# A change to a kernel

A Trainium2 kernel in Tile. Each change is traced through the code before it is run; then its result is given, and at the end why.

## The inputs

From the reference program:

~~~python
D_MODEL = 1024
BATCH = 1
SEQ = 2048
DEPTH = 1
PLE_DIM = 256
RW_HEADS = 8
RW_HEAD = 64
RW_DIM = RW_HEADS * RW_HEAD
RW_DECAY_LORA = 64
RW_A_LORA = 64
RW_GATE_LORA = 128
RW_GN_EPS = 64e-5
HG_HEADS = 4
HG_EXPAND = 128
HG_HEAD_V = 128
HG_KDIM = HG_HEADS * HG_EXPAND
HG_VDIM = HG_HEADS * HG_HEAD_V
HG_CHUNK = 64
N_BRANCH = 2
C_R = 0
C_K = C_R + RW_DIM
C_V = C_K + RW_DIM
C_WD = C_V + RW_DIM
C_AD = C_WD + RW_DECAY_LORA
C_GD = C_AD + RW_A_LORA
C_RW_END = C_GD + RW_GATE_LORA
C_Q = C_RW_END
C_F = C_Q + HG_KDIM
C_I = C_F + HG_KDIM
C_OG = C_I + HG_VDIM
C_GATE = C_OG + HG_VDIM
N_IN = C_GATE + N_BRANCH * D_MODEL
RW_COLS = C_RW_END
N_GROUPS = 4
EXPERTS_PER_GROUP = 8
N_EXPERTS = N_GROUPS * EXPERTS_PER_GROUP
TOP_K = 2
D_EXPERT = 512
MOE_BLOCK = 128
LN_EPS = 1e-5
RMS_EPS = 1e-6
DEEPNORM_ALPHA = (2 * DEPTH) ** 0.25
DEEPNORM_BETA = (8 * DEPTH) ** -0.25
kernel_name = 'hybrid_rwkv7_hgrn2_hmoe_deepnorm'
_first_inputs = setup_inputs
~~~

The reference program's inputs, by name, type and shape:

~~~text
x: float32 [1, 2048, 1024]
p: float32 [1, 1, 2048, 256]
w_in: float32 [1, 1024, 5888]
rw_mu: float32 [1, 1792]
rw_w0: float32 [1, 512]
rw_w_up: float32 [1, 64, 512]
rw_a0: float32 [1, 512]
rw_a_up: float32 [1, 64, 512]
rw_g_up: float32 [1, 128, 512]
rw_k_k: float32 [1, 512]
rw_k_a: float32 [1, 512]
rw_r_k: float32 [1, 8, 64]
rw_gn_w: float32 [1, 512]
rw_gn_b: float32 [1, 512]
w_a_out: float32 [1, 512, 1024]
hg_lb_logits: float32 [2, 512]
hg_norm_w: float32 [1, 512]
w_b_out: float32 [1, 512, 1024]
w_o: float32 [1, 1024, 1024]
ln1_g: float32 [1, 1024]
ln1_b: float32 [1, 1024]
router_g_w: float32 [1, 1024, 4]
router_g_b: float32 [1, 4]
router_e_w: float32 [1, 1024, 32]
router_e_b: float32 [1, 32]
w1: float32 [1, 32, 1024, 512]
w3: float32 [1, 32, 1024, 512]
w2: float32 [1, 32, 512, 1024]
ln2_g: float32 [1, 1024]
ln2_b: float32 [1, 1024]
w_pe: float32 [1, 256, 1024]
w_pg: float32 [1, 1024, 1024]
~~~

## The kernel

This version passes the check below. Parts that the changes do not touch are left out, as marked.

~~~python
import math
from contextlib import ExitStack, nullcontext
import concourse.bass as bass
import concourse.tile as tile
from concourse import mybir
from concourse.bass import ds
from concourse._compat import with_exitstack
from concourse.masks import make_identity
F32 = mybir.dt.float32
F32R = mybir.dt.float32r
BF16 = mybir.dt.bfloat16
I32 = mybir.dt.int32
U32 = mybir.dt.uint32
U8 = mybir.dt.uint8
AF = mybir.ActivationFunctionType
ALU = mybir.AluOpType
AX = mybir.AxisListType
PSUM = bass.MemoryType.PSUM
DRAM = bass.MemoryType.DRAM
T = 2048
D = 1024
TB = 512
NB = T // TB
KB = D // 128
C0 = math.exp(-0.5)
ALPHA = 2.0 ** 0.25
LN_EPS = 1e-5
RMS_EPS = 1e-6
GN_EPS = 64e-5
NE = 32
DE = 512
TT = T // 128
NS = T + 128
CAPS = (192, 184, 176, 176) + (152,) * 4 + (144,) * 4 + (136,) * 4 + (128,) * 16
MAXOV = 64
NPE = 6
PRT = 6
YG = 6
ORDER = tuple(i // 2 if i % 2 == 0 else 16 + i // 2 for i in range(NE))
@with_exitstack
def hybrid_kernel(ctx, tc, x, p, w_in, rw_mu, rw_w0, rw_w_up, rw_a0, rw_a_up, rw_g_up, rw_k_k, rw_k_a,
# ... lines 42 to 46 left out
    V, S, G, PE = nc.vector, nc.scalar, nc.gpsimd, nc.tensor
    def pools(side="left"):
        st = ExitStack()
        def pool(name, space=None):
            return st.enter_context(tc.tile_pool(name=name, bufs=1, side=side, reuse_waits="tile",
                                                 **({} if space is None else {"space": space})))
        return st, pool
    def split(hi, lo, src, scale=None, pool=False):
        a = S.activation(hi, src, AF.Copy, **({} if scale is None else {"scale": scale}))
        if scale is None:
            v = (G if pool else V).tensor_tensor(lo, src, hi.bitcast(F32), op=ALU.subtract)
        else:
            v = V.scalar_tensor_tensor(lo, src, scale, hi.bitcast(F32), op0=ALU.mult, op1=ALU.subtract)
        return a.ins, v.ins
    def copy(eng, o, i):
        if eng == "S":
            S.activation(o, i, AF.Copy)
        else:
            (V if eng == "V" else G).tensor_copy(o, i)
# ... lines 66 to 80 left out
    def weave(streams):
        for _ in woven(streams):
            pass
    kp = ctx.enter_context(tc.tile_pool(name="kp", bufs=1))
    dr = ctx.enter_context(tc.tile_pool(name="dr", bufs=1, space=DRAM))
    ident = kp.tile([128, 128], F32, name="ident")
    make_identity(nc, ident)
    neghalf = kp.tile([128, 8], F32, name="neghalf")
    V.memset(neghalf, -0.5)
    ya_d, yb_d, gt_d = ([dr.tile([n, 128, TB], F32, name=f"{nm}_d{b}") for b in range(NB)]
# ... lines 91 to 93 left out
    x1_d = dr.tile([T, D], F32, name="x1_d")
    tokbuf = dr.tile([NE * NS, 2], I32, name="tokbuf")
    ybuf = dr.tile([2 * T + 127 * 64 + NS // 8, D], F32, name="ybuf")
    pe_d = dr.tile([T, D], F32, name="pe_d")
    ov_d = dr.tile([MAXOV, 2], I32, name="ov_d")
    def phase_a(pool, lpool):
# ... lines 100 to 104 left out
        GS, GSL = (4, 4, 4, 4), (4, 4, 4, 4)
        WI, WG, WC, WH, WN = 42.0, 12.0, 40.0, 32.0, 32.0
        YO, YG2, YL, YE = 1.6, 1.4, 3.0, 19.0
        UB, TMPB, WB, RW = 6, 4, 3, 1.0
        def ut(name):
            return t2k.tile([128, 512], F32, tag="u", bufs=UB, name=name)
        def tt(name, tag="t"):
            if tag == "t":
                return t2k.tile([128, 512], F32, tag="t", bufs=TMPB, name=name)
            return cl.tile([128, 512], F32, tag="c", bufs=2, name=name)
        def bank(tag, bufs, name):
            return (psl if tag == "ch" else ps).tile([128, 512], F32, tag=tag, bufs=2, name=name)
        wp = pool("wp")
        def x_load(b, i, hf, al=ut):
            xr = al(f"xr{b}_{i}_{hf}")
            t0 = b * TB + 128 * i
            nc.sync.dma_start(xr, x[0, t0:t0 + 128, 512 * hf:512 * hf + 512])
            return xr
        def w_load(ct, u, name):
            raw = wp.tile([128, 4, 128], F32, tag="wraw", bufs=WB, name=f"{name}r{u}")
            nc.sync.dma_start(raw, w_in[0, 512 * u:512 * u + 512, 128 * ct:128 * ct + 128].rearrange("(k q) c -> q k c", q=128))
            return raw
        wpre = []
        def wtile(ct, name):
            res = []
            for u in range(2):
                raw = wpre.pop(0) if wpre else w_load(ct, u, name)
                hi = wp.tile([128, 4, 128], F32R, tag="whi", bufs=WB, name=f"{name}h{u}")
                lo = wp.tile([128, 4, 128], F32R, tag="wlo", bufs=WB, name=f"{name}l{u}")
                split(hi, lo, raw)
                res.append((hi, lo))
            return res
        xp = pool("xp")
        xlast = []
        def load_x(b, xh, xl, tags):
            for hf in range(2):
                xr = [xpre.pop(0) for i in range(TB // 128)]
                for k in range(4):
                    kk = 4 * hf + k
                    pt = bank(tags[kk % len(tags)], 2, f"px{b}_{hf}_{k}")
                    for i in range(TB // 128):
                        PE.transpose(pt[:, 128 * i:128 * i + 128], xr[i][:, k * 128:(k + 1) * 128], ident)
                    for t_, c in ((xh, "h"), (xl, "l")):
                        t_.append(xp.tile([128, TB], F32R, tag=f"x{c}{kk}", name=f"x{c}{b}_{kk}"))
                    xlast[:] = split(xh[kk], xl[kk], pt)
                    yield 0.5
# ... lines 151 to 154 left out
        for _ in range(4):
            next(g)
        wsplit = wtile(12, "w0_12")
        for _ in g:
# ... lines 159 to 162 left out
        def vec(src, n, name):
            t = (cl if name == "gnw" else cp).tile([128, n], F32, name=name)
            nc.sync.dma_start(t, src.rearrange("(a q) -> q a", q=128))
            return t
        mu = vec(rw_mu[0], 14, "mu")
        omu = cp.tile([128, 14], F32, name="omu")
# ... lines 169 to 174 left out
        nkk = cp.tile([128, 4], F32, name="nkkv")
# ... lines 176 to 178 left out
        okah = cp.tile([128, 4], F32, name="okah")
# ... lines 180 to 187 left out
        plb = cp.tile([128, 4], F32, name="plb")
# ... lines 189 to 196 left out
        lb = cp.tile([128, 4], F32, name="lb")
        V.tensor_tensor(lb, lg0, lg1, op=ALU.mult)
        hlb = cp.tile([128, 4], F32, name="hlb")
        V.tensor_scalar(hlb, lb, -0.5, 0.5, op0=ALU.mult, op1=ALU.add)
        nhlb = cp.tile([128, 4], F32, name="nhlb")
        V.tensor_scalar(nhlb, hlb, -1.0, None, op0=ALU.mult)
        V.tensor_tensor(plb, lb, hlb, op=ALU.add)
        wua_h = cp.tile([128, 512], F32R, name="wua_h")
        wua_l = cp.tile([128, 512], F32R, name="wua_l")
        gu_h = cl.tile([128, 512], F32R, name="gu_h")
        gu_l = cl.tile([128, 512], F32R, name="gu_l")
# ... lines 208 to 215 left out
        def zt(shape, name):
            t = (cl if name[:2] in ("Sb", "ST") else rw).tile(shape, F32, name=name)
            G.memset(t, 0.0)
            return t
        carry = zt([128, 14], "carry")
        ev = pool("ev")
        def mm3(o, w, xs, hook=None):
            n = len(w) * 4
            for i in range(n):
                wh, wl = w[i // 4]
                xh, xl = xs[0][i], xs[1][i]
                PE.matmul(o, wh[:, i % 4, :], xh, start=(i == 0), stop=False)
                PE.matmul(o, wh[:, i % 4, :], xl, start=False, stop=False)
                PE.matmul(o, wl[:, i % 4, :], xh, start=False, stop=(i == n - 1))
                if hook is not None:
                    next(hook)
        done = set()
        HAU = [(h, a, u) for h in range(2) for a in range(2) for u in range(2)]
        def rows(half, h):
            return slice(64 * half + 32 * h, 64 * half + 32 * h + 32)
        def turned2(dst, src, g4):
            for h in range(2):
                r = slice(64 * h, 64 * h + 64)
                for u in range(2):
                    i_ = src[r, 4 * g4 + u:4 * g4 + 4:2, :].rearrange("q c (a t) -> q c a t", a=2)
                    yield (dst[r].rearrange("q c (a x t) -> q c a x t", a=2, x=2)[:, u::2, :, h, :],
                           i_[:, :, ::-1, :] if u else i_)
        c3 = lambda t_: t_.rearrange("q (c t) -> q c t", c=8)
        def block(b):
            t0 = b * TB
            bt = {}
            def proj(ct, hook=None):
                w = wtile(ct, f"w{b}_{ct}") if b or ct != 12 else wsplit
                pp = bank("pp", 2, f"pp{b}_{ct}")
                mm3(pp, w, (bt["xh"], bt["xl"]), hook)
                return pp
            def shifted(ct):
                pp = proj(ct)
                m = t2k.tile([128, 520], F32, tag="m", bufs=1, name=f"m{b}_{ct}")
                S.activation(m[:, 1:513], pp, AF.Copy, scale=mu[:, ct:ct + 1])
                G.tensor_copy(m[:, 0:1], carry[:, ct:ct + 1])
                u = ut(f"u{b}_{ct}")
                V.scalar_tensor_tensor(u, pp, omu[:, ct:ct + 1], m[:, 0:512], op0=ALU.mult, op1=ALU.add)
                G.tensor_copy(carry[:, ct:ct + 1], m[:, 512:513])
                return u
            def prep():
                if b == 0:
                    bt["xh"], bt["xl"] = x0
                lh = bt["lh"] = ev.tile([128, 512], F32R, tag="lh", name=f"lh{b}")
                ll = bt["ll"] = ev.tile([128, 512], F32R, tag="ll", name=f"ll{b}")
                gh = bt["gh"] = cl.tile([128, 512], F32R, tag="gh", bufs=2, name=f"gh{b}")
                gl = bt["gl"] = cl.tile([128, 512], F32R, tag="gl", bufs=2, name=f"gl{b}")
# ... lines 268 to 276 left out
            def lora(wh, wl, ah, al, r, hp, name, tag="rw"):
                o = bank(tag, 2, name)
                c = slice(128 * hp, 128 * hp + 128)
                PE.matmul(o, wh[r, c], ah[r], start=True, stop=False)
                PE.matmul(o, wh[r, c], al[r], start=False, stop=False)
                PE.matmul(o, wl[r, c], ah[r], start=False, stop=True)
                return o
            def rstd_bcast(sq, ones, n, eps, opm, name, tag):
# ... lines 285 to 287 left out
                sm = cl.tile([128, 8], F32, tag="sm", bufs=4, name=name + "s")
                V.tensor_scalar(sm, pr[:, 0:8], eps, None, op0=opm)
                rs = cl.tile([128, 8], F32, tag="sm", bufs=4, name=name + "r")
# ... lines 291 to 300 left out
            def s1a(hp, ukv, st):
                n = f"{b}_{hp}"
                r_, k_, v_ = ukv
                RI = RIs[hp % 2]
# ... lines 305 to 319 left out
                wc = cl.tile([128, 8], F32, tag="wc", bufs=3, name="wc" + n)
# ... lines 321 to 346 left out
                bv = cl.tile([128, 512], F32, tag="bv", bufs=3, name="bv" + n)
# ... lines 348 to 351 left out
            def g1(hp, st):
# ... lines 353 to 367 left out
                Lsc = st["L", hp] = dr.tile([4, 8, 32, 32], F32, tag="Lsc", bufs=2, name="Lsc" + n)
# ... lines 369 to 372 left out
            def inv(hp, st):
                n = f"{b}_{hp}"
                Lsc = st["L", hp]
                Msc = dr.tile([4, 8, 32, 32], F32, tag="Msc", bufs=2, name="Msc" + n)
                Lt = ev.tile([128, 32, 32], F32, tag="LX", bufs=1, name="Lt" + n)
# ... lines 378 to 381 left out
                M = ev.tile([128, 8, 32], F32, tag="M", bufs=1, name="M" + n)
# ... lines 383 to 388 left out
                for j in range(30, -1, -1):
                    r0 = j // 4
                    pr = ev.tile([128, 8, 32], F32, tag="pr", bufs=1, name=f"pr{n}_{j}")
# ... lines 392 to 404 left out
            def g2(hp, st):
                n = f"{b}_{hp}"
                at, v_, wc, bv = st[hp]
                RI = RIs[hp % 2]
                st["YH"] = YH = ev.tile([128, 8, 2, 128], F32, tag="YH", bufs=1, name="YH" + n)
                Vb = cl.tile([128, 8, 128], F32, tag="Vb", bufs=2, name="Vb" + n)
# ... lines 411 to 454 left out
            def ops(hp, st):
                n = f"{b}_{hp}"
                wc, bv, Vb = st[hp]
                RI = RIs[hp % 2]
                YH = st["YH"]
                GP = cl.tile([128, 8, 128], F32, tag="GP", bufs=1, name="GP" + n)
                HK = cl.tile([128, 8, 128], F32, tag="HK", bufs=1, name="HK" + n)
# ... lines 462 to 464 left out
                def four(g4, lhs, rhs, name):
                    o = bank("rw", 3, name + n + f"_{g4}")
                    for j in range(4):
                        PE.matmul(o[:, 128 * j:128 * j + 128], lhs(4 * g4 + j), rhs(4 * g4 + j), start=True, stop=True)
                    return o
                gs = (slice(0, 4), slice(4, 8))
                Y = YH[:, :, 0, :]
# ... lines 472 to 495 left out
            def chain(hp, st):
                wc, bv, Vb, GP, HK = st[hp]
                n = f"{b}_{hp}"
                y = cl.tile([128, 512], F32, tag="y", bufs=1, name="y" + n)
# ... lines 500 to 523 left out
            def hgrn(h, hook=None):
                n = f"{b}_{h}"
                ht = lambda name: t2k.tile([128, 512], F32, tag="h", bufs=5, name=name)
                c4 = lambda t_: t_.rearrange("q (c t) -> q c t", c=4)
                def turned(dst, src, *args, **kw):
                    S.activation(c4(dst)[:, 0::2, :], c4(src)[:, 0::2, :], *args, **kw)
                    S.activation(c4(dst)[:, 1::2, :], c4(src)[:, 1::2, ::-1], *args, **kw)
# ... lines 531 to 550 left out
                att = ev.tile([128, 4, 128], F32, tag="att", bufs=1, name="att" + n)
# ... lines 552 to 561 left out
                for lv in range(7):
# ... lines 563 to 569 left out
                    kc = ev.tile([128, 256], F32, tag="kc", bufs=2, name=f"kc{lv}" + n)
# ... lines 571 to 581 left out
                    Tn = ev.tile([128, 256 >> lv % 2], F32, tag=f"T{lv % 2}", bufs=1,
# ... lines 583 to 622 left out
            def gates(js):
                for j in js:
                    pp = proj(30 + j)
                    gt = ev.tile([128, 512], F32, tag="gt", bufs=2, name=f"gt{b}_{j}")
                    S.activation(gt, pp, AF.Tanh, scale=0.5)
                    nc.sync.dma_start(gt_d[b][j], gt)
                    yield 5.2
            def rkv3(hp, us):
                r_ = shifted(hp)
                yield 5.2
                k_ = shifted(4 + hp)
                yield 5.2
                v_ = shifted(8 + hp)
                us[hp] = (r_, k_, v_)
                yield 5.2
            def next_x():
                xpre.extend(x_load(b, i % 4, i // 4, ut if i < 5 else tt) for i in range(8))
                bt["xh"], bt["xl"] = [], []
                return load_x(b, bt["xh"], bt["xl"], ("hg", "pp"))
# ... lines 642 to 646 left out
        def seq(*gens):
            for g in gens:
                yield from g()
        blocks = [block(b) for b in range(nblk)]
        for _ in blocks[0]["prep"]():
            pass
        behind_x.close()
        onesbd = cp.tile([128, 128], F32, name="onesbd")
# ... lines 655 to 657 left out
        ones2 = cp.tile([128, 2], F32, name="ones2")
# ... lines 659 to 661 left out
        ones2n = cl.tile([128, 2], F32, name="ones2n")
        V.tensor_scalar(ones2n, ones2, 1.0 / 64.0, None, op0=ALU.mult)
        ones128 = cp.tile([128, 2], F32, name="ones128")
        V.memset(ones128, 1.0 / 128.0)
        cen = cp.tile([128, 128], F32, name="cen")
        V.scalar_tensor_tensor(cen, onesbd, -1.0 / 64.0, ident, op0=ALU.mult, op1=ALU.add)
        bc0 = cp.tile([128, 1], F32, name="bc0")
        V.memset(bc0, -C0 / 16.0)
        bc1 = cp.tile([128, 1], F32, name="bc1")
        V.memset(bc1, C0 / 16.0)
        strictP = cp.tile([128, 2, 64], F32, name="strictP")
        strictH = cp.tile([128, 2, 2, 64], F32, name="strictH")
        inclP = cp.tile([128, 2, 64], F32, name="inclP")
        inclT = cp.tile([128, 64], F32, name="inclT")
        hsel = cp.tile([128, 2], F32, name="hsel")
# ... lines 677 to 695 left out
        d1 = cp.tile([128, 8, 65], BF16, name="d1")
        V.memset(d1, 0.0)
        V.memset(d1[:, :, 0:1], 1.0)
        hm = cp.tile([128, 7, 128], U8, name="hm")
# ... lines 700 to 710 left out
        wz = rw.tile([128, 8, 65], F32, name="wz")
        wiz = rw.tile([128, 8, 65], F32, name="wiz")
        RIs = [rw.tile([128, 9, 64], F32, name=f"RI{i}") for i in range(2)]
        BKI = rw.tile([128, 8, 192], F32, name="BKI")
# ... lines 715 to 720 left out
        A3 = rw.tile([128, 8, 192], F32, name="A3")
# ... lines 722 to 726 left out
        Lak = rw.tile([128, 8, 128], F32, name="Lak")
        AN = rw.tile([128, 8, 128], F32, name="AN")
        MI = [zt([128, 4, 128], f"MI{a}") for a in range(2)]
        Sbd = zt([128, 128], "Sbd")
        ST = [zt([128, 128], f"ST{hp}") for hp in range(4)]
        HS = [zt([128, 128], f"HS{h}") for h in range(4)]
# ... lines 733 to 735 left out
        for n in range(4 * nblk):
# ... lines 737 to 754 left out
            elif not last:
                N = blocks[n // 4 + 1]
# ... lines 757 to 764 left out
        B = blocks[nblk - 1]
        weave([(B["ops"](3), 9.0), (B["gates"](range(j, 16)), 5.2 * (16 - j) + 0.1)])
        return B["chain"](3)
    def ln_rows(pl, s, n, bufs=2):
        stt = pl.tile([128, 2, 6], F32, tag="lst", bufs=bufs, name="lst" + n)
        for hf in range(2):
            V.bn_stats(stt[:, hf, :], s[:, 512 * hf:512 * hf + 512])
        mv = pl.tile([128, 2], F32, tag="lmv", bufs=bufs, name="lmv" + n)
        V.bn_aggr(mv, stt.rearrange("q a b -> q (a b)"))
        rs = pl.tile([128, 2], F32, tag="lrs", bufs=bufs, name="lrs" + n)
        V.tensor_scalar(rs[:, 1:2], mv[:, 1:2], LN_EPS, None, op0=ALU.add)
        G.tensor_tensor(rs[:, 0:1], rs[:, 1:2], neghalf[:, 0:1], op=ALU.pow)
        V.scalar_tensor_tensor(rs[:, 1:2], mv[:, 0:1], -1.0, rs[:, 0:1], op0=ALU.mult, op1=ALU.mult)
        return rs
    NT = 2
    PADW = 552
    PY, PY2, PW, PW2, PO = (), (), (1, 5, 9, 13), (), (0, 1, 2, 3, 4, 5, 6, 7)
    BT = 128 * NT
    def phase_b1(pool):
        ps = pool("psb1", PSUM)
        mp, wx, yp, bp, w0, w1_ = (pool(n_) for n_ in ("mg", "wabx", "yb", "b1", "wab0", "wab1"))
        wx.tile([128, PADW], F32, name="wpad")
        wab = []
        def load_w(c):
            t = (w0, w1_, wx, wx)[c].tile([128, KB, 256], F32, name=f"wab{c}")
            for u, src in enumerate((w_a_out, w_b_out)):
                nc.sync.dma_start(t[:, 4 * u:4 * u + 4, :],
                                  src[0, :, 256 * c:256 * c + 256].rearrange("(k q) c -> q k c", q=128))
            wab.append(t)
        def outp(b, res):
# ... lines 795 to 798 left out
            for k in range(8):
                src = (ya_d if k < 4 else yb_d)[BT * b // TB][k % 4]
                raw = yp.tile([128, BT], F32, tag="yr", bufs=3, name=f"yr{b}_{k}")
                nc.sync.dma_start(raw, src[:, t0:t0 + BT])
                h = yp.tile([128, BT], F32R, tag="yh", bufs=10, name=f"yh{b}_{k}")
                l = yp.tile([128, BT], F32R, tag="yl", bufs=10, name=f"yl{b}_{k}")
# ... lines 805 to 809 left out
            for d in range(KB):
                n = f"{b}_{d}"
                w = []
                for u in range(2):
                    h = bp.tile([128, 4, 128], F32R, tag="wh", bufs=3, name=f"wh{n}_{u}")
                    l = bp.tile([128, 4, 128], F32R, tag="wl", bufs=3, name=f"wl{n}_{u}")
# ... lines 816 to 818 left out
                gt = bp.tile([128, 2, BT], F32, tag="gt", bufs=3, name="gt" + n)
                nc.sync.dma_start(gt, gt_d[BT * b // TB].rearrange("(u d) q t -> d q u t", u=2)[d][:, :, t0:t0 + BT])
                pp = ps.tile([128, 2, BT], F32, tag="pp", bufs=2, name="pp" + n)
# ... lines 822 to 829 left out
                mh = mp.tile([128, BT], F32R, tag="mh", bufs=11, name="mh" + n)
                ml = mp.tile([128, BT], F32R, tag="ml", bufs=11, name="ml" + n)
# ... lines 832 to 835 left out
    def phase_b2(pool, outp, mg, last):
# ... lines 837 to 840 left out
        rgw = wb.tile([128, KB, 4 + NE], F32, name="rgw")
        rgb = wb.tile([128, 4 + NE], F32, name="rgb")
        g1 = wb.tile([128, D], F32, name="g1")
        b1 = wb.tile([128, D], F32, name="b1")
        woh, wol = [], []
        for k in reversed(range(KB)):
            woh.insert(0, wb.tile([128, D], F32R, name=f"woh{k}"))
            wol.insert(0, wb.tile([128, D], F32R, name=f"wol{k}"))
        with tc.high_priority():
            for k in range(KB):
                raw = sp.tile([128, D], F32, tag="s", bufs=3, name=f"wo{k}")
                nc.sync.dma_start(raw, w_o[0, 128 * k:128 * k + 128, :])
                split(woh[k], wol[k], raw, pool=k in PO)
        zf = bp.tile([128, D], F32, tag="xr", bufs=2, name="zf")
# ... lines 855 to 866 left out
        def small_(shape, name, dt=F32):
            return bp.tile(shape, dt, tag="sm" + name, bufs=1, name="sm" + name)
        def first(d, io, oh, name, small):
            shp = list(d.shape)
            m = shp[-1]
            cand = small(shp, name + "c")
            V.scalar_tensor_tensor(cand, d, 0.0, io[:, None, :].to_broadcast(shp), op0=ALU.is_equal, op1=ALU.mult)
            mi = small(shp[:-1], name + "m")
            V.tensor_reduce(mi, cand, axis=AX.X, op=ALU.min)
            V.tensor_tensor(oh, io[:, None, :].to_broadcast(shp), mi.unsqueeze(2).to_broadcast(shp), op=ALU.is_equal)
        def route(b, lg, i0=0, NT=NT):
# ... lines 878 to 924 left out
            pr = ps.tile([128, NT, 2, NE], F32, tag="lg", bufs=1, name=f"pr{b}_{i0}")
# ... lines 926 to 936 left out
            sl = bp.tile([128, NT, 2], I32, tag=f"sli{NT}", bufs=2, name=f"sli{b}_{i0}")
# ... lines 938 to 946 left out
        def fin(b, mg):
            lg = bp.tile([128, NT, 4 + NE], F32, tag="lgs", bufs=2, name=f"lgs{b}")
            for i in range(NT):
                n = f"{b}_{i}"
                r0 = b * BT + 128 * i
                xr = bp.tile([128, D], F32, tag="xr", bufs=2, name="xr" + n)
                nc.sync.dma_start(xr, x[0, r0:r0 + 128, :])
                s = sp.tile([128, D], F32, tag="s", bufs=3, name="s" + n)
                for hf in range(2):
                    cs = slice(512 * hf, 512 * hf + 512)
                    po = ps.tile([128, 512], F32, tag="po", bufs=2, name=f"po{n}_{hf}")
# ... lines 958 to 965 left out
                    V.scalar_tensor_tensor(s[:, cs], xr[:, cs], ALPHA, po, op0=ALU.mult, op1=ALU.add)
                rs = ln_rows(bp, s, n)
                for cs in ((slice(0, 512), slice(512, D)) if r0 + 128 == T else (slice(0, D),)):
                    S.activation(s[:, cs], s[:, cs], AF.Identity, scale=rs[:, 0:1], bias=rs[:, 1:2])
                    V.tensor_tensor(s[:, cs], s[:, cs], g1[:, cs], op=ALU.mult)
                    V.tensor_tensor(s[:, cs], s[:, cs], b1[:, cs], op=ALU.add)
                nc.sync.dma_start(x1_d[r0:r0 + 128, :], s)
                if "xf" in dbg:
                    nc.sync.dma_start(dbg["xf"][r0:r0 + 128, :], s)
                yield 0.5
                xT = bp.tile([128, KB, 128], F32, tag="xT", bufs=2, name="xT" + n)
                for hf in range(2):
                    pt = ps.tile([128, 4, 128], F32, tag="tr", bufs=2, name=f"tr{n}_{hf}")
                    for k in range(4):
                        c = 128 * (4 * hf + k)
                        PE.transpose(pt[:, k, :], s[:, c:c + 128], ident)
                    S.activation(xT[:, 4 * hf:4 * hf + 4, :], pt, AF.Copy)
                    yield 0.5
                pl = ps.tile([128, 4 + NE], F32, tag="lg", bufs=1, name="pl" + n)
# ... lines 985 to 994 left out
        for b in range(nb):
# ... lines 996 to 999 left out
            else:
                last()
            weave(streams)
            mg = nx
    def pe_setup(hold, tmp):
        pall = {}
        for pl, a, n in ((tmp, NPE, TT - NPE), (hold, 0, NPE)):
            t = pl.tile([128, n, 256], F32, name=f"pall{a}")
# ... lines 1008 to 1010 left out
            if a:
                ws = []
                for k in range(2):
                    raw = tmp.tile([128, D], F32, tag="po", bufs=3, name=f"wper{k}")
                    nc.sync.dma_start(raw, w_pe[0, 128 * k:128 * k + 128, :])
                    ws.append(tuple(hold.tile([128, D], F32R, name=f"wpe{c}{k}") for c in "hl"))
                    split(*ws[k], raw)
        def run(wp_, ps, tiles, tags, keep=None, last=None):
            (ot, ob), (tt, tb), (qt, qb) = tags
            def front(i):
                pt = ps.tile([128, 512], F32, tag=tt, bufs=tb, name=f"pT{i}")
                for k in range(2):
                    PE.transpose(pt[:, 128 * k:128 * k + 128], pall[i][:, 128 * k:128 * k + 128], ident)
                h = wp_.tile([128, 256], F32R, tag="ph", bufs=2, name=f"ph{i}")
                l = wp_.tile([128, 256], F32R, tag="pl", bufs=2, name=f"pl{i}")
                split(h, l, pt[:, 0:256])
                return h, l
            nx = front(tiles[0])
            for i in tiles:
# ... lines 1030 to 1032 left out
                o = wp_.tile([128, D], F32, tag=ot, bufs=ob, name=f"peo{i}")
                for c in range(2):
                    cs = slice(512 * c, 512 * c + 512)
                    pq = ps.tile([128, 512], F32, tag=qt, bufs=qb, name=f"pe{i}_{c}")
                    with tc.issue_after(last[0]) if last else nullcontext():
                        for k, (wh, wl) in enumerate(ws):
                            ks = slice(128 * k, 128 * k + 128)
                            PE.matmul(pq, h[:, ks], wh[:, cs], start=(k == 0), stop=False)
                            PE.matmul(pq, l[:, ks], wh[:, cs], start=False, stop=False)
                            PE.matmul(pq, h[:, ks], wl[:, cs], start=False, stop=(k == 1))
                    a = S.activation(o[:, cs], pq, AF.Copy)
                    if last:
                        last[1] = a.ins
                    yield 1.4
                if keep is None:
                    nc.gpsimd.dma_start(pe_d[128 * i:128 * i + 128, :], o)
                else:
                    keep[i] = o
            if keep is not None:
                hst.close()
        return run
    def plan(pp, ppool):
        ps = ppool("psp", PSUM)
        def sm(shape, name, dt=F32):
            return pp.tile(shape, dt, name="p_" + name)
        E = slice(0, NE)
# ... lines 1059 to 1064 left out
        def col(row, name):
            t = sm([NE, NE], name + "t")
            V.tensor_tensor(t, row, id32, op=ALU.mult)
            c = sm([NE, 1], name)
            V.tensor_reduce(c, t, axis=AX.X, op=ALU.add)
            return c
        def dot(a, row, name):
            t = sm([NE, NE], name + "t")
            V.tensor_tensor(t, a, row, op=ALU.mult)
            c = sm([NE, 1], name)
            V.tensor_reduce(c, t, axis=AX.X, op=ALU.add)
            return c
        caprow = sm([NE, NE], "caprow")
        i = 0
        while i < NE:
            j = i
            while j < NE and CAPS[j] == CAPS[i]:
                j += 1
            G.memset(caprow[:, i:j], float(CAPS[i]))
# ... lines 1084 to 1094 left out
        R = sm([NE, NE], "R")
        V.tensor_scalar(R, io32[0:NE], rank, None, op0=ALU.is_equal)
        pr = ps.tile([128, 512], F32, name="p_pr")
        PE.matmul(pr[:, 0:NE], ecol.to_broadcast([NE, 128]), R, start=True, stop=True)
        V.tensor_copy(ordi, pr[:, 0:NE])
        def rest():
# ... lines 1101 to 1137 left out
    def overflow():
        n = nc.values_load(novi[0:1, 0:1], min_val=0, max_val=MAXOV)
        with tc.For_i(0, n, 1) as i:
            st, pl = pools()
            with st:
                ps = pl("pso", PSUM)
                op = pl("op")
                ob = op.tile([1, 2], I32, name="ob")
# ... lines 1146 to 1148 left out
                it = op.tile([128, 2], I32, name="oit")
                nc.sync.dma_start(it, tokbuf[ds(f, 128), :])
                xg = op.tile([128, D], F32, tag="ox", bufs=1, name="oxg")
                G.indirect_dma_start(out=xg, out_offset=None, in_=x1_d,
                                     in_offset=bass.IndirectOffsetOnAxis(ap=it[:, 0:1], axis=0))
                xT = op.tile([128, KB, 128], F32, name="oxT")
                for hf in range(2):
                    pt = ps.tile([128, 4, 128], F32, tag="h", bufs=1, name=f"otr{hf}")
# ... lines 1157 to 1160 left out
                def part(src, k, c, name):
                    wt = op.tile([128, 512], F32, tag="ow", bufs=2, name=f"o{name}_{k}_{c}")
                    nc.sync.dma_start(wt, src[0].rearrange("e (k q) c -> e k q c", q=128)[ds(e, 1)]
                                      .rearrange("a k q c -> (a k) q c")[k][:, 512 * c:512 * c + 512])
                    return wt
                ph = []
                for nm, w in (("w1", w1), ("w3", w3)):
                    o = ps.tile([128, 4, 128], F32, tag="h", bufs=1, name="op" + nm)
# ... lines 1169 to 1174 left out
                t = op.tile([128, 4, 128], F32, name="ot")
# ... lines 1176 to 1178 left out
                y = op.tile([128, D], F32, tag="ox", bufs=1, name="oy")
                py = [ps.tile([128, 512], F32, tag=f"y{c}", bufs=1, name=f"opy{c}") for c in range(2)]
# ... lines 1181 to 1187 left out
    def moe(pool, fill):
        mx = pool("mx")
        mp = pool("mp")
        RAWB, HLB = 15, 6
        w1e, w3e, w2e = (w[0].rearrange("e (k q) c -> e q k c", q=128) for w in (w1, w3, w2))
        def hold(s):
            return CAPS[s], CAPS[s] > 128
        def gather(it, rows, name):
            xg = mx.tile([128, D], F32, tag="xg", bufs=3, name="xg" + name)
            i_ = G.indirect_dma_start(out=xg[0:rows], out_offset=None, in_=x1_d,
                                      in_offset=bass.IndirectOffsetOnAxis(ap=it[0:rows, 0:1], axis=0))
            return xg, it, i_
        def load(names, s, st):
            for nm, src, c in (("w1", w1e, 2), ("w3", w3e, 2), ("w2", w2e, 1)):
                if nm in names:
                    for j in range(4):
                        if (nm, j) in st:
                            continue
                        if len(sts) == 1 and (nm, j) == ("w1", 2):
                            return
                        t = mp.tile([128, c, 1024 // c], F32, tag="raw", bufs=RAWB, name=f"{nm}_{s}_{j}")
                        behind[0] = nc.sync.dma_start(
                            t, src[ds(st["e"], 1)].rearrange("a q k c -> (a q) k c")[:, c * j:c * j + c, :])
                        st[nm, j] = t
        def hl(raw, n):
            h = mp.tile([128, 1024], F32R, tag="hi", bufs=HLB, name="h" + n)
            l = mp.tile([128, 1024], F32R, tag="lo", bufs=HLB, name="l" + n)
            f = raw.rearrange("q k c -> q (k c)")
            lead[0] = split(h, l, f)[0]
            return h, l
        def xpose(s, st, light):
            cap = CAPS[s]
            if light:
                xh = mr.tile([128, KB, 128], F32R, tag="xTh", bufs=2, name=f"xTh{s}")
                xl = mr.tile([128, KB, 128], F32R, tag="xTl", bufs=2, name=f"xTl{s}")
                st["x"] = (xh, xl)
            else:
                xT = mx.tile([128, KB, CAPS[0]], F32, tag="xT", bufs=2, name=f"xT{s}")
                st["x"] = xT
            for hf in range(2):
                pt = ps.tile([128, 4, 128], F32, tag="tr", bufs=2, name=f"tr{s}_{hf}")
# ... lines 1229 to 1237 left out
            if not light:
                rem = cap - 128
                pt = ps.tile([128, 512], F32, tag="tr", bufs=2, name=f"trr{s}")
# ... lines 1241 to 1245 left out
        def silu(h1, h3, t, u, n):
            S.activation(t, h1, AF.Tanh, scale=0.5)
            V.scalar_tensor_tensor(t, t, 1.0, h1, op0=ALU.add, op1=ALU.mult)
            V.scalar_tensor_tensor(u, t, 0.5, h3, op0=ALU.mult, op1=ALU.mult)
        def second(s, st):
# ... lines 1251 to 1257 left out
            for m0, rows, parts in tiles:
                py = [ps.tile([128, 512], F32, tag="y", bufs=2, name=f"py{s}_{m0}_{c}") for c in range(2)]
# ... lines 1260 to 1271 left out
                y = mr.tile([128, D], F32, tag="y", bufs=2, name=f"y{s}_{m0}")
# ... lines 1273 to 1285 left out
        def hid(s):
            return [mr.tile([128, 4, 128], F32R, tag=tg, bufs=2, name=f"{tg}{s}") for tg in ("hTh", "hTl")]
        def light(s, st):
            xh, xl = st["x"]
            ph = []
            for nm in ("w1", "w3"):
                o = ps.tile([128, 512], F32, tag="h", bufs=4, name=f"{nm}p{s}")
# ... lines 1293 to 1302 left out
            t = mr.tile([128, 512], F32, tag="t", bufs=2, name=f"t{s}")
            u = mr.tile([128, 512], F32, tag="u", bufs=2, name=f"u{s}")
            silu(ph[0], ph[1], t, u, s)
            st["u"] = u
        def heavy(s, st):
# ... lines 1308 to 1312 left out
            hr = st["hr"] = mr.tile([128, 4, 128], F32R, tag="hr", bufs=2, name=f"hr{s}")
# ... lines 1314 to 1316 left out
            for nm in ("w1", "w3"):
                ph[nm] = [ps.tile([128, 2, 256], F32, tag="h", bufs=4, name=f"{nm}p{s}_{j}") for j in range(2)]
# ... lines 1319 to 1324 left out
            for j in range(2):
                t = mr.tile([128, 2, 256], F32, tag="t", bufs=2, name=f"t{s}_{j}")[:, :, 0:cap]
                u = mr.tile([128, 2, 256], F32, tag="u", bufs=2, name=f"u{s}_{j}")[:, :, 0:cap]
                silu(ph["w1"][j][:, :, 0:cap], ph["w3"][j][:, :, 0:cap], t, u, f"{s}_{j}")
                js = slice(2 * j, 2 * j + 2)
                split(hh[:, js], hlo[:, js], u[:, :, 0:128])
                split(hr[:, js, 0:rem], hr[:, js, off:off + rem], u[:, :, 128:cap])
        def stage_b(s):
            st = sts[s]
# ... lines 1334 to 1337 left out
            pt = ps.tile([128, 4, 128], F32, tag="tr", bufs=2, name=f"trh{s}")
            for j in range(4):
                PE.transpose(pt[:, j, :], st["u"][:, 128 * j:128 * j + 128], ident)
            st["h"] = hid(s)
            split(*st["h"], pt)
            yield 0.5
            yield from second(s, st)
        sts = {}
        sc = []
        lastmm = [None]
        behind = [None]
        lead = [None, None]
        def front(s):
            st = sts[s] = {}
            with tc.issue_after(behind[0].ins) if behind[0] is not None else nullcontext():
                e = st["e"] = nc.sync.value_load(ordi[0:1, s:s + 1], min_val=0, max_val=NE - 1)
            q = nc.sync
            if lead[1] is not None:
                q = nc.scalar
                with tc.issue_after(lead[1]):
                    e = q.value_load(ordi[0:1, s:s + 1], min_val=0, max_val=NE - 1)
            nt = 1 + (CAPS[s] > 128)
            it = rp.tile([128, 2, 2], I32, tag="it", bufs=4, name=f"it{s}")
# ... lines 1361 to 1364 left out
        def run(*gens):
            weave([(g, c) for g, c in gens])
        def stage_a(s):
            return (heavy(s, sts[s]), 17.5) if CAPS[s] > 128 else (light(s, sts[s]), 10.6)
        def prep(s):
            return (xpose(s, sts[s], CAPS[s] <= 128), 1.5)
# ... lines 1371 to 1380 left out
        for i in range(-1, NE):
            a, b, n = (ORDER[i + d] if 0 <= i + d < NE else None for d in (1, 0, 2))
            if n is not None:
                if n not in sts:
                    front(n)
                load(("w1", "w3"), n, sts[n])
            if a is not None:
                load(("w2",), a, sts[a])
                run(stage_a(a), *([prep(n)] if n is not None else []))
            if b is not None:
                run((stage_b(b), 1.0))
                del sts[b]
        rpool[0].close()
        return lastmm[0]
    def final(pool, lastmm):
        ps = pool("psf", PSUM)
# ... lines 1397 to 1401 left out
        def wload(src, n, name, res):
            raws = []
            def ld(k):
                raws.append(fy.tile([128, D], F32, tag="yg", bufs=YG, name=f"{name}r{k}"))
                nc.sync.dma_start(raws[k], src[128 * k:128 * k + 128, :])
            for k in range(YG):
                ld(k)
            yield
            for k in range(n):
                if k >= YG:
                    ld(k)
                raw = raws[k]
                res.append(tuple(fw.tile([128, D], F32R, name=f"{name}{c}{k}") for c in "hl"))
                split(*res[k], raw)
                yield 1.0
        def trans(src, n, name):
            h = fp.tile([128, n, 128], F32R, tag=f"xh{n}", bufs=2, name=name + "h")
            l = fp.tile([128, n, 128], F32R, tag=f"xl{n}", bufs=2, name=name + "l")
            for hf in range(0, n, 4):
                m = min(4, n - hf)
                pt = ps.tile([128, 4, 128], F32, tag="tr", bufs=2, name=f"{name}t{hf}")
                for k in range(m):
                    c = 128 * (hf + k)
                    PE.transpose(pt[:, k, :], src[:, c:c + 128], ident)
                split(h[:, hf:hf + m, :], l[:, hf:hf + m, :], pt[:, 0:m, :])
            return h, l
        def prod(xT, ws, cs, name, tag):
            o = ps.tile([128, 512], F32, tag=tag, bufs=3, name=name)
            h, l = xT
            for k, (wh, wl) in enumerate(ws):
                PE.matmul(o, h[:, k, :], wh[:, cs], start=(k == 0), stop=False)
                PE.matmul(o, l[:, k, :], wh[:, cs], start=False, stop=False)
                PE.matmul(o, h[:, k, :], wl[:, cs], start=False, stop=(k == len(ws) - 1))
            return o
        def fetch(i, st):
            x1 = st["x1"] = fa.tile([128, D], F32, tag="x1", bufs=2, name=f"x1_{i}")
            nc.sync.dma_start(x1, x1_d[128 * i:128 * i + 128, :])
            S.activation(x1, x1, AF.Copy, scale=ALPHA)
        def head(i, st):
            if "x1" not in st:
                fetch(i, st)
            x1 = st["x1"]
            for k in range(2):
                yg = fy.tile([128, D], F32, tag="yg", bufs=YG, name=f"yg{i}_{k}")
                st["yg"] = nc.sync.dma_start(yg, ybuf[256 * i:256 * i + 256, :].rearrange("(q k) c -> k q c", k=2)[k])
                V.scalar_tensor_tensor(x1, yg, wts[:, i, k:k + 1], x1, op0=ALU.mult, op1=ALU.add)
            yield 1.0
            rs = ln_rows(fp, x1, f"f{i}")
            x2 = st["x2"] = fp.tile([128, D], F32, tag="x2", bufs=4, name=f"x2_{i}")
            for cs in ((slice(0, 512), slice(512, D)) if i == 0 else (slice(0, D),)):
                S.activation(x1[:, cs], x1[:, cs], AF.Identity, scale=rs[:, 0:1], bias=rs[:, 1:2])
                V.tensor_tensor(x1[:, cs], x1[:, cs], g2[:, cs], op=ALU.mult)
                V.tensor_tensor(x2[:, cs], x1[:, cs], b2[:, cs], op=ALU.add)
            yield 1.0
            st["x2T"] = trans(x2, KB, f"x2T{i}")
            yield 1.0
        def tail(i, st):
            o = st["x2"]
            pe = kept.get(i)
            if pe is None:
                pe = fa.tile([128, D], F32, tag="pe", bufs=NPE, name=f"pe{i}")
                nc.sync.dma_start(pe, pe_d[128 * i:128 * i + 128, :])
            for c in range(2):
# ... lines 1465 to 1467 left out
                th = fp.tile([128, 512], F32, tag="th", bufs=2, name=f"th{i}_{c}")
                S.activation(th, pg_, AF.Tanh, scale=0.5)
                V.scalar_tensor_tensor(th, th, 1.0, pe[:, cs], op0=ALU.add, op1=ALU.mult)
                V.scalar_tensor_tensor(o[:, cs], th, 0.5, o[:, cs], op0=ALU.mult, op1=ALU.add)
# ... lines 1472 to 1474 left out
        ws = wload(w_pg[0], KB, "wpg", wpg)
        next(ws)
        st = {}
        fetch(0, st)
        g2 = fw.tile([128, D], F32, name="g2")
        b2 = fw.tile([128, D], F32, name="b2")
        last = [lastmm.ins, None]
        early = fill[0](fa, ps, range(NPE), (("pe", NPE), ("tr", 2), ("b", 3)), kept, last)
        h0 = head(0, st)
        with tc.high_priority():
            next(h0)
        with tc.issue_after(st["yg"].ins):
            nc.sync.dma_start(g2, ln2_g[0:1].to_broadcast([128, D]))
            nc.sync.dma_start(b2, ln2_b[0:1].to_broadcast([128, D]))
        for _ in early:
            with tc.issue_after(last[1]):
                next(ws, None)
        for _ in ws:
            pass
        with tc.high_priority():
            for _ in h0:
                pass
        for i in range(TT):
            nx = {}
# ... lines 1499 to 1504 left out
    ast, apool = pools()
    if "ya_in" not in dbg:
        st, pool = pools("right")
        with st:
            tail = phase_a(pool, apool)
    bst, bpool = pools("right")
# ... lines 1511 to 1516 left out
    mg = []
    weave(([] if tail is None else [(tail, 21.0)]) + [(outp(0, mg), 20.8)])
    ast.close()
    rp = ctx.enter_context(tc.tile_pool(name="rp", bufs=1, reuse_waits="tile"))
    iot = rp.tile([128, 64], F32, name="iot")
    ioi = rp.tile([128, 64], I32, name="ioi")
    G.iota(ioi, pattern=[[1, 64]], base=0, channel_multiplier=0)
    G.tensor_copy(iot, ioi)
    iop = rp.tile([128, 1], F32, name="iop")
    ipi = rp.tile([128, 1], I32, name="ipi")
    G.iota(ipi, pattern=[[1, 1]], base=0, channel_multiplier=1)
    G.tensor_copy(iop, ipi)
    io4 = rp.tile([128, 4], F32, name="io4")
    G.tensor_scalar(io4, iot[:, 0:4], -4.0, None, op0=ALU.add)
    io8 = rp.tile([128, 8], F32, name="io8")
    G.tensor_scalar(io8, iot[:, 0:8], -8.0, None, op0=ALU.add)
    ebase = rp.tile([128, NE], F32, name="ebase")
    G.tensor_scalar(ebase, iot[:, 0:NE], float(NS), None, op0=ALU.mult)
    base = rp.tile([128, NE], F32, name="base")
    G.tensor_copy(base, ebase)
    slt = rp.tile([128, 128], BF16, name="slt")
# ... lines 1538 to 1540 left out
    onesb = rp.tile([128, 128], BF16, name="onesb")
    G.memset(onesb, 1.0)
    tokid = rp.tile([128, TT, 2], I32, name="tokid")
    G.iota(tokid[:, :, 0], pattern=[[128, TT]], base=0, channel_multiplier=1)
    G.iota(tokid[:, :, 1], pattern=[[256, TT]], base=0, channel_multiplier=2)
    tokid1 = rp.tile([128, TT, 2], I32, name="tokid1")
    G.iota(tokid1[:, :, 0], pattern=[[128, TT]], base=0, channel_multiplier=1)
    G.iota(tokid1[:, :, 1], pattern=[[256, TT]], base=1, channel_multiplier=2)
    slot = rp.tile([128, TT, 2], F32, name="slot")
    wts = rp.tile([128, TT, 2], F32, name="wts")
    ordi = rp.tile([128, NE], I32, name="ordi")
    novi = rp.tile([1, 2], I32, name="novi")
    (hst, hpool), (fst, fpool) = pools("right"), pools("right")
    fill = []
    def last():
        bst.close()
        hold = hpool("hold")
        tmp = fpool("pe")
        fill.append(pe_setup(hold, tmp))
        fill.append((tmp, fpool("pspe", PSUM)))
    pst, pool = pools()
    with pst:
        pp = pool("pp")
        st, pool = pools()
        with st:
            phase_b2(pool, outp, mg, last)
        if "eid" in dbg:
            nc.sync.dma_start(dbg["eid"], slot)
            nc.sync.dma_start(dbg["ew"], wts)
        st, ppool = pools("right")
        with st:
            plan(pp, ppool)()
        def run_fill():
            weave([(fill[0](*fill[1], range(NPE, TT), (("po", 3), ("pt", 1), ("pe", 2))), 1.0)])
            fst.close()
# ... lines 1576 to 1578 left out
    st, pool = pools()
    with st:
        final(pool, lastmm)
_INS = ("x", "p", "w_in", "rw_mu", "rw_w0", "rw_w_up", "rw_a0", "rw_a_up", "rw_g_up", "rw_k_k", "rw_k_a", "rw_r_k",
        "rw_gn_w", "rw_gn_b", "w_a_out", "hg_lb_logits", "hg_norm_w", "w_b_out", "w_o", "ln1_g", "ln1_b",
        "router_g_w", "router_g_b", "router_e_w", "router_e_b", "w1", "w3", "w2", "ln2_g", "ln2_b", "w_pe", "w_pg")
def kernel(**inputs):
# ... lines 1586 to 1590 left out
    for name in _INS:
        a = _np.ascontiguousarray(inputs[name])
        arrays[f"in_{name}_dram"] = a
        args.append(nc.dram_tensor(f"in_{name}_dram", a.shape, mybir.dt.from_np(a.dtype), kind="ExternalInput").ap())
    args.append(nc.dram_tensor("out_0_dram", (1, T, D), F32, kind="ExternalOutput").ap())
# ... lines 1596 to 1600 left out
~~~

## The check

Each version is built for the chip and then run in the instruction-level simulator with its race detector on. The run must end, and the outputs must be finite and agree with the reference within bounds. A version can fail by a data race, a semaphore race, a deadlock, NaN or inf, wrong values, a read of memory that it has not written, or a refusal by the build. The simulator fills memory that was never written with NaN and refuses most reads of bytes that still belong to an earlier tile. Tile gives a tile its slot at its first write; tiles of one tag take their slots in the order in which the code first writes them, while other ready work may be reordered; a deadlock over slots is found when the kernel is built. The race detector takes semaphore waits and drains, with what follows from them, as order. Queue order serves between TensorE's matmuls and transposes, except in the row-tile case below; on another engine it does not order a compute instruction's write after an earlier compute instruction's read, whatever the distance. It also counts as data races, when nothing orders them, two engines on one PSUM bank and 32-partition quadrant, reads included; two matmuls from different row tiles of one tiling mode into one bank and quadrant; and two Pool instructions in which different Q7 cores both read or both write the same 16 partitions, the cores being counted from each operand's start partition. A wait on an engine's compute instruction covers its earlier compute instructions. Most reads of SBUF or PSUM bytes last written under another tensor's name are refused, padding included.

## Change 1, to the kernel above

~~~diff
--- before.py
+++ after.py
@@ -1040,7 +1040,8 @@
                             PE.matmul(pq, h[:, ks], wh[:, cs], start=(k == 0), stop=False)
                             PE.matmul(pq, l[:, ks], wh[:, cs], start=False, stop=False)
                             PE.matmul(pq, h[:, ks], wl[:, cs], start=False, stop=(k == 1))
-                    a = S.activation(o[:, cs], pq, AF.Copy)
+                    with tc.issue_after(last[2]) if last and last[2] is not None else nullcontext():
+                        a = S.activation(o[:, cs], pq, AF.Copy)
                     if last:
                         last[1] = a.ins
                     yield 1.4
@@ -1412,7 +1413,7 @@
                     ld(k)
                 raw = raws[k]
                 res.append(tuple(fw.tile([128, D], F32R, name=f"{name}{c}{k}") for c in "hl"))
-                split(*res[k], raw)
+                lo[0] = split(*res[k], raw)[1]
                 yield 1.0
         def trans(src, n, name):
             h = fp.tile([128, n, 128], F32R, tag=f"xh{n}", bufs=2, name=name + "h")
@@ -1435,7 +1436,8 @@
             return o
         def fetch(i, st):
             x1 = st["x1"] = fa.tile([128, D], F32, tag="x1", bufs=2, name=f"x1_{i}")
-            nc.sync.dma_start(x1, x1_d[128 * i:128 * i + 128, :])
+            with tc.issue_after(behind[0]) if i == 1 else nullcontext():
+                nc.sync.dma_start(x1, x1_d[128 * i:128 * i + 128, :])
             S.activation(x1, x1, AF.Copy, scale=ALPHA)
         def head(i, st):
             if "x1" not in st:
@@ -1449,7 +1451,7 @@
             rs = ln_rows(fp, x1, f"f{i}")
             x2 = st["x2"] = fp.tile([128, D], F32, tag="x2", bufs=4, name=f"x2_{i}")
             for cs in ((slice(0, 512), slice(512, D)) if i == 0 else (slice(0, D),)):
-                S.activation(x1[:, cs], x1[:, cs], AF.Identity, scale=rs[:, 0:1], bias=rs[:, 1:2])
+                st["id"] = S.activation(x1[:, cs], x1[:, cs], AF.Identity, scale=rs[:, 0:1], bias=rs[:, 1:2])
                 V.tensor_tensor(x1[:, cs], x1[:, cs], g2[:, cs], op=ALU.mult)
                 V.tensor_tensor(x2[:, cs], x1[:, cs], b2[:, cs], op=ALU.add)
             yield 1.0
@@ -1472,24 +1474,34 @@
             nc.sync.dma_start(out[0, 128 * i:128 * i + 128, :], o)
             yield 0.1
         wpg = []
+        lo, behind = [None], [None]
         ws = wload(w_pg[0], KB, "wpg", wpg)
         next(ws)
         st = {}
         fetch(0, st)
         g2 = fw.tile([128, D], F32, name="g2")
         b2 = fw.tile([128, D], F32, name="b2")
-        last = [lastmm.ins, None]
+        last = [lastmm.ins, None, None]
         early = fill[0](fa, ps, range(NPE), (("pe", NPE), ("tr", 2), ("b", 3)), kept, last)
         h0 = head(0, st)
+        for i in range(YG + 2):
+            next(early)
+            if i < YG:
+                with tc.issue_after(last[1]):
+                    next(ws)
         with tc.high_priority():
+            with tc.issue_after(lo[0]):
+                next(h0)
+            behind[0] = st["yg"].ins
+            with tc.issue_after(behind[0]):
+                nc.sync.dma_start(g2, ln2_g[0:1].to_broadcast([128, D]))
+                nc.sync.dma_start(b2, ln2_b[0:1].to_broadcast([128, D]))
             next(h0)
-        with tc.issue_after(st["yg"].ins):
-            nc.sync.dma_start(g2, ln2_g[0:1].to_broadcast([128, D]))
-            nc.sync.dma_start(b2, ln2_b[0:1].to_broadcast([128, D]))
+        last[2] = st["id"].ins
+        with tc.issue_after(last[2]):
+            for _ in ws:
+                pass
         for _ in early:
-            with tc.issue_after(last[1]):
-                next(ws, None)
-        for _ in ws:
             pass
         with tc.high_priority():
             for _ in h0:
~~~

### Trace

**Step 1. The hunks in order.**
- Hunk 1, `run` in `pe_setup`: the copy of `pq` into `o[:, cs]` gets an `issue_after(last[2])` when that entry is set. It touches ScalarE order, PSUM tag `qt` and tile `peo`.
- Hunk 2, `wload`: `lo[0]` keeps the VectorE instruction of each split.
- Hunk 3, `fetch`: the load of `x1_1` goes behind `behind[0]` on the sync queue.
- Hunk 4, `head`: `st["id"]` keeps the Identity activation.
- Hunk 5, the start of `final`: eight steps of `early` with six of `ws`; two steps of `h0` with the `g2`, `b2` loads between them; the rest of `ws`; the rest of `early`. No shape, tag or buffer count changes.

**Step 2. Are the new names bound, and are they the right objects?** `split` ends in `return a.ins, v.ins`, so `lo[0]` is already an instruction, made on VectorE because `scale` is None and `pool` is False. `lo, behind = [None], [None]` stands before `ws = wload(...)` and before `fetch(0, st)`. Neither `wload` nor `fetch` rebinds those names; they store into or read an element, so the closures reach the lists of `final`. `st["yg"]` is the result of `dma_start` and `.ins` is taken from it; `st["id"]` comes from `S.activation`, whose `.ins` the code already takes in `last[1] = a.ins`. In `run_fill` `last` is None, and `last and last[2] is not None` is then false, which selects `nullcontext()`. In `final` the list has three entries. All names hold.

**Step 3. Do the generators yield often enough?** `early` runs over `range(NPE)`, six tiles with `yield 1.4` for each of two halves: 12 yields. The loop takes YG + 2 = 8, so it stops after tile 3, half 1. After the first `next(early)`, `last[1]` is set, since the yield follows `last[1] = a.ins`; the `issue_after(last[1])` at i = 0 has a real instruction. `ws` was advanced once to its bare `yield` with six loads traced; it then has eight yields. Six are taken: k = 0..5, at each of which `if k >= YG` is false. `raw6` and `raw7` are left for the later loop. No StopIteration can arise. `for _ in early` still exhausts the generator, so `keep[5] = o` and `hst.close()` still run.

**Step 4. The order of tag `yg`: could six slots lock?** First writes in code order are wpgr0..wpgr5, then yg0_0 and yg0_1, then wpgr6 and wpgr7. Before the change the order was the same: the two `yg` tiles came from the early `next(h0)`, then the seventh and eighth `next(ws)`. yg0_0 takes the slot of wpgr0, freed by split 0; yg0_1 that of wpgr1, freed by split 1; wpgr6 and wpgr7 those of wpgr2 and wpgr3. Each of those splits needs only its own load and an `early` copy. None needs a `yg` tile, so the slots turn over.

**Step 5. Do the added edges close a cycle?**
- V: the two `scalar_tensor_tensor` of the first `next(h0)` go behind split 5's subtraction. Split 5 needs wpgr5 and an S instruction behind the copy of tile 2, half 1. That copy needs matmuls behind `lastmm`. Nothing there waits on `x1`.
- Sync: `g2` and `b2` go behind the yg0_1 load, which waits for split 1 and for `ybuf`. Split 1 needs neither.
- S: the splits of wpgr6 and wpgr7 and the copies of tiles 4 and 5 go behind the second Identity (columns 512 to 1023). That Identity needs `rs`, hence `x1`, hence splits 0, 1 and 5 and both `yg` loads. At that trace point `last[2]` is still None for tiles 0 to 3, so the copies that feed splits 0..5 carry no edge to the Identity.
- Sync again: `x1_1` goes behind yg0_1, which precedes it in every chain.

The graph is acyclic as printed.

**Step 6. Can PSUM slots tie `early` to the Identity?** `early` uses `tr` (2) and `b` (3). With its copies held back, matmuls of tile 4 (two banks) and tile 5 half 0 can fill three `b` slots and then stop. The Identity path of the first two `h0` steps uses SBUF tiles `lst`, `lmv`, `lrs`, `x2` and no PSUM. The transposes in `trans` belong to the third step, traced after `early` is exhausted, so `tr` keeps its former order. The stall on `b` ends when the Identity issues. Lines 1030 to 1032, where the next `front` presumably stands, are left out; a `front` needs `tr`, `ph` and `pl` only, none of which the Identity touches.

**Step 7. Are `g2` and `b2` written before they are read?** The second `next(h0)` runs the multiplications with `g2[:, cs]` and the additions with `b2[:, cs]`. Both `dma_start` calls now stand between the two `next(h0)`, so writer precedes reader in code and Tile tracks a true dependence. `issue_after` only orders issue, and on a DMA queue issue is not completion: the Trainium skill's DMA page has later work wait for the completion semaphore. The data order here does not rest on the edge but on Tile's tracked access to `g2`, `b2`, `x1` and `yg`.

**Step 8. `last[2]` and `behind[0]` at use.** The second step of `h0` ends at the `yield 1.0` after the loop over the two slices, so `st["id"]` is slice 2 when `.ins` is read. `behind[0]` is filled before the main loop, where a `fetch(1, ...)` is reached at the earliest through `head(1, ...)`; the loop's lines 1499 to 1504 are left out. No printed call reaches `fetch` with i = 1 sooner.

**Step 9. Does more live at once while `hold` is open?** `ln_rows` and `x2` are now made before `hst.close()`. Per partition: `fw` 64 KiB of weights plus 8; `yg` 24; `x1` 8; `pe` 24; `ph` and `pl` 4; `x2` 16; `xh8` and `xl8` 16; `th` 4; together 168 KiB. `hold` has pall 6 and wpe 16, so 190 KiB, against about 208 usable. The remaining `kp` and `rp` tiles are a few KiB by their printed shapes. Pool lines 1397 to 1401 are left out, but the sum leaves room even with everything live.

**Step 10. Races and values.** `o`, `pq`, `x1` and the split halves keep their operands and engines; arithmetic and accumulation order are unchanged. The bank sharing of S against PE on `pq` is still a producer and consumer of one tile. The added edges remove no wait: every dropped `issue_after` concerned only order between instructions on S or sync with no shared data beyond what is tracked.

**Step 11. Weighing.** No fault was found. The riskiest access is the load of yg0_0 and yg0_1 into slots of wpgr0 and wpgr1, now with V and S edges behind it; it closes on the line `if i < YG:` with `next(ws)`, which traces splits 0 to 5 free of any edge to `last[2]`. The forecast is that the version builds, ends and agrees with the reference, with a small remainder for the unseen lines.

Verdict before the run: it passes the check (chance of passing: 90 in 100).

### Result

The version passed the check.

## Why change 1 passed

A near version read memory that it had not written, or went out of bounds:

~~~text
RuntimeError: Attempt to read data for sbuf tensor g2_30858 (id: 5112) accessed memory that's potentially conflicting with
  - rgw_18153 (line 841, id: 2796)
  - g1_18155 (line 843, id: 2798)
  - xT1_23955 (line 1226, id: 3909)
  - xT3_24849 (line 1226, 
~~~

From that version to this one:

~~~diff
--- before.py
+++ after.py
@@ -1437,5 +1437,6 @@
         def fetch(i, st):
             x1 = st["x1"] = fa.tile([128, D], F32, tag="x1", bufs=2, name=f"x1_{i}")
-            nc.sync.dma_start(x1, x1_d[128 * i:128 * i + 128, :])
+            with tc.issue_after(behind[0]) if i == 1 else nullcontext():
+                nc.sync.dma_start(x1, x1_d[128 * i:128 * i + 128, :])
             S.activation(x1, x1, AF.Copy, scale=ALPHA)
         def head(i, st):
@@ -1474,5 +1475,5 @@
             yield 0.1
         wpg = []
-        lo = [None]
+        lo, behind = [None], [None]
         ws = wload(w_pg[0], KB, "wpg", wpg)
         next(ws)
@@ -1492,8 +1493,9 @@
             with tc.issue_after(lo[0]):
                 next(h0)
+            behind[0] = st["yg"].ins
+            with tc.issue_after(behind[0]):
+                nc.sync.dma_start(g2, ln2_g[0:1].to_broadcast([128, D]))
+                nc.sync.dma_start(b2, ln2_b[0:1].to_broadcast([128, D]))
             next(h0)
-        with tc.issue_after(st["yg"].ins):
-            nc.sync.dma_start(g2, ln2_g[0:1].to_broadcast([128, D]))
-            nc.sync.dma_start(b2, ln2_b[0:1].to_broadcast([128, D]))
         last[2] = st["id"].ins
         with tc.issue_after(last[2]):
~~~

The second step of `h0` is now traced before the rest of `early`, and it reads `g2[:, cs]` and `b2[:, cs]`. That is where it could most easily have broken: a read traced before its tile has any write gives Tile no producer to wait for. What keeps it right is the place of the two loads, `nc.sync.dma_start(g2, ...)` and `nc.sync.dma_start(b2, ...)`, between the two `next(h0)`. The first step needs neither tile, and it sets `st["yg"]`, on which the loads hang.

The near version had both `next(h0)` in a row and the loads below them, so `V.tensor_tensor(x1[:, cs], x1[:, cs], g2[:, cs], op=ALU.mult)` came first. Its message fits: the read of `g2_30858` met bytes still under `rgw_18153`, `g1_18155` and `xT` names. In the unchanged kernel the second step ran only in the last `for _ in h0`, after both loads.

The rule comes from the check and the message: most reads of bytes last written under another tensor's name are refused, this one among them. The `issue_after(behind[0])` edge only places the loads behind the last `yg` load; what makes the multiplication wait for the data is the tracked dependence, which requires the write to be traced first.

On a chip. No chip run of this version is shown, and a pass in the simulator leaves that open.

The trace in hindsight. The forecast was right. Step 7 decided it: it asks whether `g2` and `b2` are written before they are read and closes on the loads between the two `next(h0)`, the very lines that the near version lacked there. Step 11 ranks the `yg` slot loads as the riskiest access instead; the near run failed on `g2`, not on those slots.

Recounted: 12 yields of `early`, 8 taken, ending at tile 3's second half; six splits traced; 168 KiB and 190 KiB in step 9 add up.

The pass settles the left-out pool lines behind step 9, the `front` call guessed in step 6 and the main loop in step 8, for the build and the simulator only.

To carry over. When a generator's step is advanced earlier in the trace, list the tiles that step reads and check that each one's load is already traced above that call; an issue-order edge does not replace a write traced first.
